# A change to a kernel

A Trainium2 kernel in raw Bass for eight cores. Each change is traced through the code before it is run; then its result is given, and at the end why.

## The inputs

From the reference program:

~~~python
D_MODEL = 1024
BATCH = 1
SEQ = 1024
DEPTH = 1
N_META = 16
D_RNN = 1280
LRU_BLOCKS = 10
LRU_BLOCK = D_RNN // LRU_BLOCKS
CONV_WIDTH = 4
LRU_C = 8.0
N_HEADS = 8
HEAD_DIM = 128
KV_RANK = 256
IDX_HEADS = 8
IDX_DIM = 64
TOPK_MAX = 256
Q_BLOCK = 128
D_FF = 4 * D_MODEL
DEEPNORM_ALPHA = (2.0 * DEPTH) ** 0.25
DEEPNORM_BETA = (8.0 * DEPTH) ** -0.25
LN_EPS = 1e-5
NEG_INF = -1e30
IN_SPLITS = (D_RNN, D_RNN, N_HEADS * HEAD_DIM, KV_RANK, IDX_HEADS * IDX_DIM, IDX_DIM, IDX_HEADS, D_MODEL, D_MODEL)
D_IN = sum(IN_SPLITS)
kernel_name = "hybrid_rglru_dsa_gated_deepnorm"
_drawn_inputs = setup_inputs
def setup_inputs(seed: int = 0) -> dict:
    key = jax.random.key(seed)
    ks = jax.random.split(key, 32)
    f32 = jnp.float32
    def nrm(k, shape, scale):
        return jax.random.normal(k, shape, f32) * scale
    u = jax.random.uniform(ks[10], (DEPTH, D_RNN), f32, 0.9, 0.999)
    a0 = u ** (1.0 / LRU_C)
    lam = jnp.log(a0) - jnp.log1p(-a0)
    return {
        "x": nrm(ks[0], (BATCH, SEQ, D_MODEL), 1.0),
        "meta_tokens": nrm(ks[1], (N_META, D_MODEL), 1.0),
        "ln_in_g": 1.0 + nrm(ks[2], (D_MODEL,), 0.02),
        "ln_in_b": nrm(ks[3], (D_MODEL,), 0.02),
        "w_in": nrm(ks[4], (DEPTH, D_MODEL, D_IN), D_MODEL ** -0.5),
        "conv_w": nrm(ks[5], (DEPTH, CONV_WIDTH, D_RNN), CONV_WIDTH ** -0.5),
        "conv_b": nrm(ks[6], (DEPTH, D_RNN), 0.02),
        "w_rg_a": nrm(ks[7], (DEPTH, LRU_BLOCKS, LRU_BLOCK, LRU_BLOCK), LRU_BLOCK ** -0.5),
        "b_rg_a": nrm(ks[8], (DEPTH, D_RNN), 0.02),
        "w_rg_x": nrm(ks[9], (DEPTH, LRU_BLOCKS, LRU_BLOCK, LRU_BLOCK), LRU_BLOCK ** -0.5),
        "b_rg_x": nrm(ks[11], (DEPTH, D_RNN), 0.02),
        "lru_lambda": lam,
        "kv_norm_g": 1.0 + nrm(ks[12], (DEPTH, KV_RANK), 0.02),
        "w_uk": nrm(ks[13], (DEPTH, N_HEADS, KV_RANK, HEAD_DIM), KV_RANK ** -0.5),
        "w_uv": nrm(ks[14], (DEPTH, N_HEADS, KV_RANK, HEAD_DIM), KV_RANK ** -0.5),
        "w_branch_a": nrm(ks[15], (DEPTH, D_RNN, D_MODEL), D_RNN ** -0.5),
        "w_branch_b": nrm(ks[16], (DEPTH, N_HEADS * HEAD_DIM, D_MODEL), (N_HEADS * HEAD_DIM) ** -0.5),
        "w_out": nrm(ks[17], (DEPTH, D_MODEL, D_MODEL), D_MODEL ** -0.5 * DEEPNORM_BETA),
        "ln1_g": 1.0 + nrm(ks[18], (DEPTH, D_MODEL), 0.02),
        "ln1_b": nrm(ks[19], (DEPTH, D_MODEL), 0.02),
        "w_up": nrm(ks[20], (DEPTH, D_MODEL, D_FF), D_MODEL ** -0.5),
        "b_up": nrm(ks[21], (DEPTH, D_FF), 0.02),
        "w_down": nrm(ks[22], (DEPTH, D_FF, D_MODEL), D_FF ** -0.5 * DEEPNORM_BETA),
        "b_down": nrm(ks[23], (DEPTH, D_MODEL), 0.02),
        "ln2_g": 1.0 + nrm(ks[24], (DEPTH, D_MODEL), 0.02),
        "ln2_b": nrm(ks[25], (DEPTH, D_MODEL), 0.02),
    }
def setup_inputs(seed=0):
    import zlib
    import numpy as np
    out = dict(_drawn_inputs(seed))
    spreads = {}
    factors = {'meta_tokens': 3.285,
     'conv_b': 2.818,
     'b_rg_a': 200.0,
     'b_rg_x': 64.0,
     'kv_norm_g': 8.0,
     'ln1_g': 2.785,
     'ln1_b': 2.688,
     'b_up': 4.592,
     'b_down': 19.037,
     'ln2_g': 23.186,
     'ln2_b': 22.849,
     'w_rg_a': 3.266}
    for name, (base, spread) in spreads.items():
        noise = np.random.default_rng([zlib.crc32(name.encode()), seed]).standard_normal(out[name].shape)
        drawn = base * np.exp(spread * noise) if base else spread * noise
        out[name] = __import__('jax').numpy.asarray(drawn.astype(out[name].dtype))
    for name, factor in factors.items():
        out[name] = (out[name] * factor).astype(out[name].dtype)
    return out
~~~

## The kernel

This version passes the check below. Parts that the changes do not touch are left out, as marked.

~~~python
from contextlib import ExitStack
import concourse.bass as bass
from concourse import mybir
F32 = mybir.dt.float32
F32R = mybir.dt.float32r
I32 = mybir.dt.int32
BF16 = mybir.dt.bfloat16
ALU = mybir.AluOpType
ACT = mybir.ActivationFunctionType
CORES = 8
P = 128
D = 1024
KC = D // P
S = 1024
META = 16
T = S + META
NT = S // P
OWN = P // CORES
D_RNN = 1280
NB = D_RNN // P
HEADS = 8
RANK = 256
RC = RANK // P
IDX_HEADS = 8
IDX_DIM = 64
N_KV = RANK + IDX_DIM + IDX_HEADS
TOPK = 256
D_FF = 4096
HALF = 512
BIAS_ROWS = (D_FF + D) // HALF
EPS = 1e-5
NEG = -1e30
ALPHA = 2.0 ** 0.25
SCALE = float(P) ** -0.5
IDX_SCALE = IDX_HEADS ** -0.5 * IDX_DIM ** -0.5
THIRD = 348
TP = 3 * THIRD
PAD = 3
PASSES = ((0, 0), (0, 1), (1, 0))
N_IN = NT + 2
ROWS = [P, META] + [P] * NT
COLS = [0, 0] + [META + P * i for i in range(NT)]
LEAD = 2
CHUNKS = NT + 1
KEYS = [META + P * (k + 1) for k in range(NT)]
UNIT = 2048
GATE_AT = KC * P
UNITS = [("qidx", i, UNIT) for i in range(2)] + [("kv", i, KC // 2 * N_KV) for i in range(2)]
UNITS += [("lru", b, (KC * P if b < NB else 0) + (2 * P if b >= 2 else 0)) for b in range(NB + 2)]
FIRST_TAIL = len(UNITS)
UNITS += [("q", i, UNIT) for i in range(4)] + [("g", i, UNIT) for i in range(2)] + [("uk", 0, UNIT)]
# ... lines 52 to 55 left out
NU = len(UNITS)
UNIT_OF = {(name, i): u for u, (name, i, _) in enumerate(UNITS)}
RING = 3
HT_SLOTS = 5
SLOTS = 2 * RING + HT_SLOTS
TAIL_SLOTS = list(range(2 * RING, SLOTS)) + [(FIRST_TAIL + n) % RING + RING * h for n in range(RING) for h in range(2)]
SLOT = [u % RING if u < FIRST_TAIL else TAIL_SLOTS[(u - FIRST_TAIL) % SLOTS] for u in range(NU)]
LRU_SPLIT = KC * P
IS_SPLIT = [not (name == "lru" and i >= NB) for name, i, _ in UNITS[:FIRST_TAIL]]
POOL_LOW = [u in (0, 2, 4) for u in range(FIRST_TAIL)]
ACC_UNITS = {"q0": ("q", 0, 2), "q1": ("q", 2, 2), "g0": ("g", 0, 2), "g1": ("g", 2, 2), "g2": ("g", 4, 1),
# ... lines 67 to 69 left out
def acc(name):
    return [("acc", name, i) for i in range(ACC_UNITS[name][2])]
def prob_rounds(k):
    chunks = list(range(1, k + 2)) + [0]
    return [chunks[c:c + 4] for c in range(0, len(chunks), 4)]
def tail_jobs():
    jobs = acc("q0") + acc("q1") + acc("g0") + [("turn", "q", m) for m in range(2)]
    jobs += [("turn", "c", m) for m in range(5)]
    jobs += [("turn", "absorb", m) for m in range(4)] + acc("g1") + [("turn", "g", 0)] + acc("g2")
    jobs += [("turn", "g", 1)] + [("turn", "g", 2)]
    fill = acc("ga0") + acc("ga1") + acc("ba") + acc("gb0") + acc("gb1")
    for s in range(NT + 2):
        jobs += [("score", s, 0)] if s < NT else []
        jobs += [fill.pop(0)] if fill else []
        if 1 <= s <= NT:
            jobs += [("turn", "prob", (s - 1, n)) for n in range(len(prob_rounds(s - 1)))]
            jobs += [fill.pop(0)] if fill else []
            jobs += [("weigh", s - 1, 0)]
        if s >= 2:
            jobs += [("turn", "o", s - 2)]
    jobs += fill + [("turn", "expand", m) for m in range(2)] + acc("bb") + [("turn", "mixed", m) for m in range(2)]
    jobs += acc("wo") + [("turn", "x1", m) for m in range(2)]
    for t in range(8):
        jobs += acc(f"up{t}") + ([("turn", "ff", t - 1)] if t else [])
    return jobs + [("turn", "ff", 7)] + acc("dn")
JOBS = tail_jobs()
ROUNDS = [j[1:] for j in JOBS if j[0] == "turn"]
ROUND_OF = [sum(j[0] == "turn" for j in JOBS[:n]) for n in range(len(JOBS))]
ACCS = []
for _j in JOBS:
    if _j[0] == "acc" and _j[1] not in ACCS:
        ACCS.append(_j[1])
ACC_BANKS = {}
for _n in ACCS:
    ACC_BANKS[_n] = (6, 7) if _n in ("ba", "bb", "wo", "dn") else (6 + int(_n[-1]) % 2,)
ACC_BY_ACT = [n for n in ACCS if n[0] in "qg"]
ACC_BY_DVE = [n for n in ACCS if n[0] not in "qg"]
def score_pieces(k):
    n = TP if k == NT - 1 else KEYS[k]
    pieces = -(-n // HALF)
    return pieces, n // pieces
def key_chunk(j):
    return (0, META) if j == 0 else (META + P * (j - 1), P)
def f32(ap):
    return ap.bitcast(F32)
def r32(ap):
    return ap.bitcast(F32R)
def refine_rsqrt(dve, var, sd, rs, tmp):
    dve.reciprocal(rs, sd)
    dve.drain()
    dve.scalar_tensor_tensor(out=tmp, in0=rs, scalar=rs, in1=var, op0=ALU.mult, op1=ALU.mult)
    dve.drain()
    dve.tensor_scalar(tmp, tmp, -0.5, 1.5, ALU.mult, ALU.add)
    dve.drain()
    dve.tensor_tensor(rs, rs, tmp, ALU.mult)
    dve.drain()
PARAMS = ("conv0", "conv1", "conv2", "conv3", "conv_b", "b_a", "b_x", "lam")
STEPS = NB + 3
EARLY_CHUNKS = 2
EARLY_JOBS = {NB: (0,), NB + 1: (1, 2), NB + 2: (3,)}
BITS = [(0, 0), (3, 0), (4, 0)] + [(2, 0)] * (NB - 3) + [(2, 3), (1, 3), (1, 0)]
def build_program(nc, io):
    es = ExitStack()
    def sb(name, shape, dt=F32):
        return es.enter_context(nc.sbuf_tensor(name, shape, dt))
    def sem(name):
        return nc.alloc_semaphore(name=name)
    ident = sb("ident", [P, P])
    unit_row = sb("unit_row", [P, NT, HEADS, OWN], BF16)
    par = sb("par", [P, len(PARAMS), NB])
    rate = sb("rate", [P, NB])
    lam_tmp = sb("lam_tmp", [P, 6, NB])
    lam_unit = sb("lam_unit", [P, NB], I32)
    core_id = sb("core_id", [1, 1], I32)
    qpos = sb("qpos", [P, 1])
    widx = sb("widx", [P, IDX_HEADS])
    eps = sb("eps", [P, 1])
    warm = sb("warm", [P, 1])
    zeros = sb("zeros", [P, KC, TP - T])
    stats = sb("stats", [P, N_IN, 2, 6])
    mv = sb("mv", [P, N_IN + 2, 2])
    var, sd, scale, tmp = (sb(n, [P, N_IN + 2]) for n in ("var", "sd", "scale", "tmp"))
    k_stats = sb("k_stats", [P, 6])
    k_mv = sb("k_mv", [P, CHUNKS, 2])
    c_ms = sb("c_ms", [P, CHUNKS])
    kv_sd = sb("kv_sd", [P, CHUNKS, 2])
    kv_rs = sb("kv_rs", [P, CHUNKS, 2])
    top, att_bias, total, inv = (sb(n, [P, NT]) for n in ("top", "att_bias", "total", "inv"))
    sel = {n: sb("sel_" + n, [P, 1], I32 if n in ("found", "bit", "cand", "neg", "more") else F32)
           for n in ("count", "rank", "rank_neg", "sign", "thr", "left", "found", "bit", "cand", "neg", "more")}
    h_own = sb("h_own", [P, D])
    maskb = sb("maskb", [P, TP], BF16)
    def region(name, columns):
        at = -(-nc.sbuf_base // 32) * 32
        sb(name, [P, columns])
        return at
    def at_columns(name, base, first, columns, dt=F32):
        return nc.alloc_sbuf_tensor_at(name, [P, columns], dt, offset=base + 4 * first)[:, :]
    B = PAD + TP + 1
    own_at = region("own_region", 2 * D)
    hTo = [at_columns(f"hTo{p}", own_at, D * p, D, F32R).rearrange("p (c n) -> p c n", c=KC) for p in range(2)]
    hTo_whole = at_columns("hTo_whole", own_at, 0, D).rearrange("p (c n) -> p c n", c=KC)
    ring_at = region("ring_region", 2 * RING * UNIT)
    select_at = region("select_region", T + T // 2)
    ctok_at = region("ctok_region", CHUNKS * RANK)
    hsel_at = region("hsel_region", NB * P)
    ht = region("ht_region", 2 * KC * TP)
    work = region("work_region", 13 * B)
    land = [at_columns(f"land{s}", ring_at, UNIT * s, UNIT) for s in range(2 * RING)]
    land += [at_columns(f"land{2 * RING + s}", ht, UNIT * s, UNIT) for s in range(HT_SLOTS)]
    slot_low = [at_columns(f"slot_low{s}", ring_at, UNIT * s, UNIT, F32R) for s in range(RING)]
    slot_high = [at_columns(f"slot_high{s}", ring_at, UNIT * (RING + s), UNIT, F32R) for s in range(RING)]
    ctok = at_columns("ctok", ctok_at, 0, CHUNKS * RANK).rearrange("p (j r) -> p j r", j=CHUNKS)
    hsel = at_columns("hsel", hsel_at, 0, NB * P).rearrange("p (b n) -> p b n", b=NB)
    hT = [t.rearrange("p (c t) -> p c t", c=KC) for t in (
        at_columns(f"hT{p}", ht, KC * TP * p, KC * TP, F32R) for p in range(2))]
# ... lines 186 to 234 left out
    ps = es.enter_context(nc.psum_tensor("ps", [P, 8, HALF], F32))
    def turned_input(n):
        return ps[:, 2 * (n % 2):2 * (n % 2) + 2, :].rearrange("p b (c n) -> p (b c) n", c=4)[:, :, 0:ROWS[n]]
    ps_qidx = ps[:, 6, :]
    ps_key = ps[:, 7, :]
    def ps_kv(j):
        return ps[0:key_chunk(j)[1], 4 + j % 2, :]
    ps_x = ps[:, 0:3, 0:THIRD]
    ps_gate = ps[:, 3:6, 0:THIRD]
    def thirds(ap):
        return ap.rearrange("p (c n) -> p c n", c=3)
    def ps_turn(m):
        return ps[:, 3 + m % 2, :]
    def ps_score(k):
        n, w = score_pieces(k)
        return ps[:, 0:n, 0:w]
# ... lines 251 to 266 left out
    cbias_ready, logits, relu_ready, summed = (sem(n) for n in ("cbias_ready", "logits", "relu_ready", "summed"))
    (x_done, x_evicted, conv_done, r_done, r_ready, i_done, i_ready, x_gated, decayed,
     folded, root_ready, driven, selected) = (sem(n) for n in (
         "x_done", "x_evicted", "conv_done", "r_done", "r_ready", "i_done", "i_ready", "x_gated", "decayed", "folded", "root_ready", "driven", "selected"))
    mask_ready, own_whole = sem("mask_ready"), sem("own_whole")
    acc_by_act, acc_by_dve, turned, t_evicted, g_folded = (sem(n) for n in (
# ... lines 273 to 278 left out
    def loads_of(u):
        return SLOT[:u + 1].count(SLOT[u])
    def uses_of(u):
        return sum(name != "lru" for name, _, _ in UNITS[:u + 1])
    def wait_slot(eng, u):
        before = [v for v in range(u) if SLOT[v] == SLOT[u] or (SLOT[u] < 2 * RING and v < FIRST_TAIL
                                                                and SLOT[v] == SLOT[u] - RING)]
        if not before and SLOT[u] >= RING:
            eng.wait_ge(x_done, NB)
        elif before and UNITS[before[-1]][0] == "lru":
            b = UNITS[before[-1]][1]
            eng.wait_ge(*((x_done, b + 1) if b < 2 else (i_done, b - 1)))
        elif before:
            eng.wait_ge(u_used, uses_of(before[-1]))
    def wait_low(eng, u):
        count = sum(IS_SPLIT[v] and POOL_LOW[v] == POOL_LOW[u] for v in range(u + 1))
        eng.wait_ge(u_low_pool if POOL_LOW[u] else u_low_dve, count)
    def raw(u):
        return land[SLOT[u]][:, 0:UNITS[u][2]]
    def split_columns(u):
        return LRU_SPLIT if UNITS[u][0] == "lru" else UNITS[u][2]
    def high(u):
        return slot_high[SLOT[u]][:, 0:split_columns(u)]
    def low(u):
        return slot_low[SLOT[u]][:, 0:split_columns(u)]
    def wait_loaded(eng, u):
        eng.wait_ge(u_loaded[SLOT[u]], 16 * loads_of(u))
    def split_high(act, u):
        wait_loaded(act, u)
        act.activation(high(u), raw(u)[:, 0:split_columns(u)], ACT.Copy).then_inc(u_high, 1)
    def split_low(eng, u):
        eng.wait_ge(u_high, sum(IS_SPLIT[:u + 1]))
        eng.tensor_tensor(low(u), raw(u)[:, 0:split_columns(u)], f32(high(u)), ALU.subtract).then_inc(
            u_low_pool if POOL_LOW[u] else u_low_dve, 1)
    def unit(name, i):
        u = UNIT_OF[name, i]
        return high(u), low(u)
    def wait_round(eng, m):
        if ROUNDS[m][0] == "g":
            eng.wait_ge(g_folded, sum(kind == "g" for kind, _ in ROUNDS[:m + 1]))
        else:
            eng.wait_ge(t_evicted, sum(kind != "g" for kind, _ in ROUNDS[:m + 1]))
    def own_columns(ap):
        return ap.rearrange("p (k j) -> p k j", j=OWN)
    def round_parts(m):
        kind, n = ROUNDS[m]
        bank = ps_turn(m)
# ... lines 326 to 337 left out
        if kind == "prob":
# ... lines 339 to 342 left out
            if full:
                js = slice(full[0], full[-1] + 1)
                out.append((four[:, 0:len(full), :], into[:, js, :]))
            if 0 in chunks:
                out.append((four[0:META, len(full), :], into[0:META, 0, :]))
            return out
        if kind == "o":
# ... lines 350 to 353 left out
    def c_chunks(n):
        return [j for j in (2 * n, 2 * n + 1) if j < CHUNKS]
    def g_blocks(n):
        return range(4 * n, min(4 * n + 4, NB))
    def last_prob(k):
        return max(m for m, (kind, n) in enumerate(ROUNDS) if kind == "prob" and n[0] == k)
    def round_of_o(k):
        return ROUNDS.index(("o", k))
    def last_round(kind):
        return max(m for m, r in enumerate(ROUNDS) if r[0] == kind)
    def acc_end(name):
        family, first, n = ACC_UNITS[name]
        return uses_of(UNIT_OF[family, first + n - 1])
    def wait_acc_read(pe, name):
        if name in ACC_BY_ACT:
            pe.wait_ge(acc_by_act, ACC_BY_ACT.index(name) + 1)
        else:
            pe.wait_ge(acc_by_dve, ACC_BY_DVE.index(name) + 1)
# ... lines 372 to 374 left out
        def load_unit(u):
            wait_slot(sp, u)
            sp.dma_start(raw(u), io["weights"][u, :, 0:UNITS[u][2]]).then_inc(u_loaded[SLOT[u]], 16)
# ... lines 378 to 413 left out
    def _(act):
        def root(n):
            rows = slice(0, ROWS[n])
            act.wait_ge(var_ready, n + 1)
            act.activation(sd[rows, n:n + 1], var[rows, n:n + 1], ACT.Sqrt).then_inc(sd_ready, 1)
        def input_high(n):
            act.wait_ge(h_turned, n + 1)
            if n == 1:
                act.wait_ge(zeroed, 1)
            dst = hTo[0][:, :, :] if n == 0 else hT[0][:, :, COLS[n]:COLS[n] + ROWS[n]]
            act.activation(dst, turned_input(n), ACT.Copy).then_inc(h_high, 1)
        def kv_squares(j):
            n = key_chunk(j)[1]
            act.wait_ge(kv_done, j + 1)
            if j >= 1:
                act.wait_ge(kv_squared, j)
            act.activation(sq_out[0:n, :], ps_kv(j)[:, 0:RANK], ACT.Square, scale=RANK ** -0.5,
                           accum_out=c_ms[0:n, j:j + 1]).then_inc(kv_squared, 1)
        def kv_roots(j):
            n = key_chunk(j)[1]
            act.wait_ge(kv_squared, j + 1)
            act.wait_ge(kv_var, j + 1)
            act.activation(kv_sd[0:n, j, 0:1], c_ms[0:n, j:j + 1], ACT.Sqrt, bias=eps[0:n, :])
            act.activation(kv_sd[0:n, j, 1:2], k_mv[0:n, j, 1:2], ACT.Sqrt, bias=eps[0:n, :]).then_inc(kv_sd_ready, 1)
        def key_high(j):
            at, n = key_chunk(j)
            act.wait_ge(k_turned, j + 3)
            act.activation(kT2[0][:, at:at + n], ps_key[:, 0:n], ACT.Copy).then_inc(k_high, 1)
        def query_high():
            act.wait_ge(u_used, uses_of(UNIT_OF["qidx", 1]))
            act.activation(r32(q_tok[:, :, 0:IDX_DIM]), ps_qidx.rearrange("p (h n) -> p h n", h=IDX_HEADS),
                           ACT.Copy).then_inc(qidx_high, 1)
        def query_stack(m):
            act.wait_ge(k_turned, m + 1)
            act.activation(qs[:, 4 * m:4 * m + 4, :], ps_key.rearrange("p (h n) -> p h n", n=P),
                           ACT.Copy).then_inc(qs_ready, 1)
# ... lines 450 to 475 left out
        for h in range(IDX_HEADS):
# ... lines 477 to 482 left out
            act.activation(relu[h % 2][:, 2 * THIRD:T], ps[:, 5, 0:T - 2 * THIRD], ACT.Relu).then_inc(relu_ready, 1)
        def tail_job(n):
            kind, name, i = JOBS[n]
            m = ROUND_OF[n]
            if kind == "acc" and i == ACC_UNITS[name][2] - 1 and name in ACC_BY_ACT:
                act.wait_ge(u_used, acc_end(name))
                t, src, by = int(name[-1]), ps[:, ACC_BANKS[name][0], :], 1.0
                if name[0] == "q":
                    dst, func = q_own[:, HALF * t:HALF * t + HALF], ACT.Copy
                elif name[:2] == "ga":
                    dst, func, by = tanh_a[:, HALF * t:HALF * t + HALF], ACT.Tanh, 0.5
                elif name[:2] == "gb":
                    dst, func, by = tanh_b[:, HALF * t:HALF * t + HALF], ACT.Tanh, 0.5
                else:
                    w = min(HALF, D_RNN - HALF * t)
                    dst, func, src = g_own[:, 0:w], ACT.Gelu_apprx_tanh, src[:, 0:w]
                    if t >= 1:
                        act.wait_ge(turned, ROUNDS.index(("g", t - 1)) + 1)
                act.activation(dst, src, func, scale=by).then_inc(acc_by_act, 1)
            elif kind == "turn":
                if name != "g":
                    act.wait_ge(turned, m + 1)
                    if name == "c" and i == 0:
                        act.wait_ge(selected, NB)
                    if name == "prob" and i[0] >= 2 and i[1] == 0:
                        act.wait_ge(weighed, i[0] - 1)
                    func = ACT.Square if name == "ff" else ACT.Copy
                    for src, dst in round_parts(m):
                        last = act.activation(dst, src, func, scale=0.5 if name == "mixed" else 1.0)
                    last.then_inc(t_evicted, 1)
                if name == "mixed" and i == 1:
                    act.wait_ge(mixed_ready, 2)
                    act.dma_start(mlp_bias[0:BIAS_ROWS, :], io["mlp_bias"]).then_inc(late_loaded["mlp_bias"], 16)
                    for const, dst in (("ln1_g", ln1_g), ("ln1_b", ln1_b)):
                        act.dma_start(dst, io[const].partition_broadcast(P)).then_inc(late_loaded[const], 16)
            elif kind == "score":
                k = name
                pieces, w = score_pieces(k)
                act.wait_ge(biased, k + 1)
                if k >= 2:
                    act.wait_ge(turned, last_prob(k - 2) + 1)
                act.activation(prob[k % 2][:, 0:pieces * w].rearrange("p (c n) -> p c n", c=pieces), ps_score(k),
                               ACT.Exp, bias=att_bias[:, k:k + 1], scale=SCALE,
                               accum_out=total[:, k:k + 1]).then_inc(exped, 1)
            elif kind == "weigh":
                k = name
                act.wait_ge(weighed, k + 1)
                act.wait_ge(inv_ready, k + 1)
                if k >= 1:
                    act.wait_ge(turned, round_of_o(k - 1) + 1)
                act.activation(o_row, ps_weigh, ACT.Copy, scale=inv[:, k:k + 1]).then_inc(o_ready, 1)
            if kind == "acc" and i == ACC_UNITS[name][2] - 1 and name in ("wo", "dn"):
                v = 1 if name == "wo" else 2
                act.activation(warm[:, :], eps[:, :], ACT.Sqrt)
                act.wait_ge(var1, v)
                act.activation(sd[:, N_IN + v - 1:N_IN + v], var[:, N_IN + v - 1:N_IN + v], ACT.Sqrt).then_inc(sd1, 1)
        def column(name, b):
            return par[:, PARAMS.index(name), b:b + 1]
        for b in range(STEPS):
            gr, gi = b - 2, b - 3
            if 1 <= b <= NB:
                act.wait_ge(x_done, b)
                if b >= 2:
                    act.wait_ge(conv_done, b - 1)
                else:
                    act.wait_ge(summed, IDX_HEADS)
                    act.wait_ge(par_loaded, 16)
                act.activation(thirds(x_pad[:, PAD:PAD + TP]), ps_x, ACT.Copy)
                if b >= 4:
                    act.wait_ge(x_gated, b - 3)
                act.activation(thirds(conv[(b - 1) % 3]), ps_x, ACT.Identity, bias=column("conv_b", b - 1),
                               scale=column("conv3", b - 1)).then_inc(x_evicted, 1)
            if gi >= 0:
                act.wait_ge(i_done, gi + 1)
                if gi >= 1:
                    act.wait_ge(driven, gi)
                act.activation(thirds(i_gate), ps_gate, ACT.Tanh, bias=column("b_x", gi), scale=0.5).then_inc(i_ready, 1)
                act.wait_ge(folded, gi + 1)
                act.activation(th, th, ACT.Sqrt, scale=-0.25).then_inc(root_ready, 1)
            if b == STEPS - 1:
                tail_job(0)
                tail_job(1)
            if b + 2 < NB:
                split_high(act, UNIT_OF["lru", b + 2])
            if 0 <= gr < NB:
                act.wait_ge(r_done, gr + 1)
                if gr == 0:
                    act.wait_ge(rate_ready, 1)
                act.drain()
                act.activation(thirds(r_gate), ps_gate, ACT.Tanh, bias=column("b_a", gr), scale=0.5).then_inc(r_ready, 1)
                act.drain()
                if gr >= 1:
                    act.wait_ge(selected, gr)
                half = rate[:, gr:gr + 1]
                act.activation(a_dec, r_gate, ACT.Exp, scale=half, bias=half)
                act.activation(th, r_gate, ACT.Tanh, scale=half, bias=half)
                act.drain()
                act.activation(hid, a_dec, ACT.Square).then_inc(decayed, 1)
            if b == 1:
                act.wait_ge(lam_neg, 1)
                act.activation(lam_tmp[:, 1, :], lam_tmp[:, 0, :], ACT.Exp).then_inc(lam_exp, 1)
                act.wait_ge(lam_plus, 1)
                act.activation(lam_tmp[:, 3, :], lam_tmp[:, 2, :], ACT.Ln).then_inc(lam_log, 1)
        for n in range(2, len(JOBS)):
            tail_job(n)
        for e in range(2):
            half = slice(HALF * e, HALF * e + HALF)
            act.wait_ge(x1_ready, 3 + e)
            act.dma_start(io["out"][:, half], x1[:, half]).then_inc(stored, 16)
    @block.vector
    def _(dve):
        dve.memset(eps[:, :], EPS).then_inc(eps_ready, 1)
        dve.memset(zeros[:, :, :], 0.0)
        dve.drain()
        for p in range(2):
            last = dve.tensor_copy(hT[p][:, :, T:TP], zeros[:, :, :])
        last.then_inc(zeroed, 1)
        dve.memset(ctok[:, 0, :], 0.0)
        dve.memset(maskb[:, T:TP], NEG)
        def statistics(n):
            rows = slice(0, ROWS[n])
            dve.wait_ge(x_loaded[n], 16)
            for c in range(2):
                dve.bn_stats(stats[rows, n, c, :], xin[n][rows, HALF * c:HALF * c + HALF])
            dve.drain()
            dve.bn_aggr(mv[rows, n, :], stats[rows, n, :, :])
            dve.drain()
            dve.tensor_tensor(var[rows, n:n + 1], mv[rows, n, 1:2], eps[rows, :], ALU.add).then_inc(var_ready, 1)
        def normalise(n):
            rows, c = slice(0, ROWS[n]), slice(n, n + 1)
            if n == 0:
                dve.wait_ge(gain_loaded, 16)
                dve.wait_ge(shift_loaded, 16)
            dve.scalar_tensor_tensor(out=xin[n][rows, :], in0=xin[n][rows, :], scalar=mv[rows, n, 0:1],
                                     in1=gain[rows, :], op0=ALU.subtract, op1=ALU.mult)
            dve.wait_ge(sd_ready, n + 1)
            refine_rsqrt(dve, var[rows, c], sd[rows, c], scale[rows, c], tmp[rows, c])
            out = h_own[:, :] if n == 0 else xin[n][rows, :]
            dve.scalar_tensor_tensor(out=out, in0=xin[n][rows, :], scalar=scale[rows, c], in1=shift_in[rows, :],
                                     op0=ALU.mult, op1=ALU.add).then_inc(h_ready, 1)
        def input_low(n):
            dve.wait_ge(h_high, n + 1)
            cols = slice(COLS[n], COLS[n] + ROWS[n])
            hi, lo = (hTo[p][:, :, :] if n == 0 else hT[p][:, :, cols] for p in range(2))
            dve.tensor_tensor(lo, turned_input(n), f32(hi), ALU.subtract).then_inc(h_low, 1)
        def query_low():
            dve.wait_ge(qidx_high, 1)
            dve.tensor_tensor(r32(q_tok[:, :, IDX_DIM:P]), ps_qidx.rearrange("p (h n) -> p h n", h=IDX_HEADS),
                              q_tok[:, :, 0:IDX_DIM], ALU.subtract).then_inc(qidx_low, 1)
        def key_statistics(j):
            n = key_chunk(j)[1]
            dve.wait_ge(kv_squared, j + 1)
            dve.bn_stats(k_stats[0:n, :], ps_kv(j)[:, RANK:RANK + IDX_DIM])
            dve.drain()
            dve.bn_aggr(k_mv[0:n, j, :], k_stats[0:n, :]).then_inc(kv_var, 1)
        def key_norm(j):
            n = key_chunk(j)[1]
            dve.wait_ge(kv_sd_ready, j + 1)
# ... lines 641 to 653 left out
        def key_low(j):
            at, n = key_chunk(j)
            dve.wait_ge(k_high, j + 1)
            dve.tensor_tensor(kT2[1][:, at:at + n], ps_key[:, 0:n], f32(kT2[0][:, at:at + n]),
                              ALU.subtract).then_inc(k_low, 1)
# ... lines 659 to 696 left out
        def select_setup():
            dve.tensor_scalar(junk, scores, 0.0, 0.0, ALU.is_ge, ALU.add, accum_out=sel["count"][:, :])
            dve.memset(sel["rank_neg"][:, :], float(T - TOPK + 1))
            dve.memset(sel["rank"][:, :], float(TOPK))
            dve.memset(sel["found"][:, :], 0)
            dve.memset(sel["bit"][:, :], 1 << 30)
            dve.drain()
            dve.tensor_scalar(sel["neg"][:, :], sel["count"][:, :], float(TOPK), None, ALU.is_lt)
            dve.tensor_scalar(sel["sign"][:, :], sel["count"][:, :], float(TOPK), None, ALU.is_ge)
            dve.drain()
            dve.copy_predicated(sel["rank"][:, :], sel["neg"][:, :], sel["rank_neg"][:, :])
            dve.tensor_scalar(sel["sign"][:, :], sel["sign"][:, :], 2.0, -1.0, ALU.mult, ALU.add)
            dve.drain()
            dve.tensor_scalar(scores, scores, sel["sign"][:, 0:1], None, ALU.mult)
            dve.drain()
        def select_bit():
            dve.tensor_tensor(sel["cand"][:, :], sel["found"][:, :], sel["bit"][:, :], ALU.bitwise_or)
            dve.drain()
            dve.tensor_scalar(junk, scores, f32(sel["cand"][:, 0:1]), 0.0, ALU.is_ge, ALU.add,
                              accum_out=sel["count"][:, :])
            dve.tensor_scalar(sel["bit"][:, :], sel["bit"][:, :], 1, None, ALU.logical_shift_right)
            dve.drain()
            dve.tensor_tensor(sel["more"][:, :], sel["count"][:, :], sel["rank"][:, :], ALU.is_ge)
            dve.drain()
            dve.copy_predicated(sel["found"][:, :], sel["more"][:, :], sel["cand"][:, :])
            dve.drain()
# ... lines 723 to 732 left out
        def mask_ties():
            dve.tensor_tensor_scan(order, equal, equal, 0.0, ALU.add, ALU.max)
            dve.drain()
            dve.scalar_tensor_tensor(out=equal, in0=order, scalar=sel["left"][:, 0:1], in1=equal, op0=ALU.is_le,
                                     op1=ALU.mult)
            dve.drain()
        def mask_write():
            dve.tensor_tensor(order, above, equal, ALU.add)
            dve.drain()
            dve.tensor_scalar(order, order, -1.0, -NEG, ALU.add, ALU.mult)
            dve.drain()
            dve.tensor_tensor(maskb[:, 0:T], order, maskb[:, 0:T], ALU.min).then_inc(mask_ready, 1)
        def column(name, b):
            return par[:, PARAMS.index(name), b:b + 1]
        dve.wait_ge(core_loaded, 16)
        core = dve.value_load(core_id[0:1, 0:1], min_val=0, max_val=CORES - 1)
# ... lines 749 to 756 left out
        def recur(g):
            dve.wait_ge(i_ready, g + 1)
            dve.scalar_tensor_tensor(out=i_gate, in0=i_gate, scalar=1.0, in1=conv[g % 3], op0=ALU.add,
                                     op1=ALU.mult).then_inc(x_gated, 1)
            dve.drain()
            dve.wait_ge(root_ready, g + 1)
            dve.tensor_tensor(th, th, i_gate, ALU.mult).then_inc(driven, 1)
            dve.drain()
            dve.tensor_tensor_scan(hid, a_dec, th, 0.0, ALU.mult, ALU.add)
            dve.drain()
            state = hid[:, META:T].rearrange("p (k c j) -> p k c j", k=NT, c=CORES)
            dve.tensor_copy(own_columns(hsel[:, g, :]), state[:, :, bass.ds(core, 1), :].rearrange(
                "p k c j -> p k (c j)")).then_inc(selected, 1)
# ... lines 770 to 787 left out
        def two_banks(ap):
            return ap.rearrange("p (b n) -> p b n", b=2)
        def tail_job(n):
            kind, name, i = JOBS[n]
            m = ROUND_OF[n]
            if kind == "acc" and i == ACC_UNITS[name][2] - 1 and name in ACC_BY_DVE:
                dve.wait_ge(u_used, acc_end(name))
                banks = ps[:, ACC_BANKS[name][0]:ACC_BANKS[name][-1] + 1, :]
                if name == "ba":
                    dve.wait_ge(acc_by_act, ACC_BY_ACT.index("ga1") + 1)
                    dve.scalar_tensor_tensor(out=two_banks(y_a), in0=two_banks(tanh_a), scalar=1.0, in1=banks, op0=ALU.add,
                                             op1=ALU.mult).then_inc(acc_by_dve, 1)
                elif name == "bb":
                    dve.wait_ge(acc_by_act, ACC_BY_ACT.index("gb1") + 1)
                    for e in range(2):
                        half = slice(HALF * e, HALF * e + HALF)
                        last = dve.scalar_tensor_tensor(out=mixed[:, half], in0=tanh_b[:, half], scalar=1.0,
                                                        in1=banks[:, e, :], op0=ALU.add, op1=ALU.mult)
                        if e == 1:
                            last.then_inc(acc_by_dve, 1)
                        dve.drain()
                        dve.tensor_tensor(mixed[:, half], mixed[:, half], y_a[:, half], ALU.add).then_inc(mixed_ready, 1)
                elif name == "wo":
                    dve.scalar_tensor_tensor(out=two_banks(res), in0=two_banks(h_own[:, :]), scalar=ALPHA, in1=banks,
                                             op0=ALU.mult, op1=ALU.add).then_inc(acc_by_dve, 1)
                    dve.drain()
                    finish_norm(0, res, ("ln1_g", ln1_g), ("ln1_b", ln1_b), x1)
                elif name == "dn":
                    dve.scalar_tensor_tensor(out=two_banks(res), in0=two_banks(x1), scalar=ALPHA, in1=banks,
                                             op0=ALU.mult, op1=ALU.add).then_inc(acc_by_dve, 1)
                    dve.drain()
                    finish_norm(1, res, ("ln2_g", ln2_g), ("ln2_b", ln2_b), x1)
                else:
                    t = int(name[2:])
                    if t >= 2:
                        dve.wait_ge(turned, ROUNDS.index(("ff", t - 2)) + 1)
                    dve.tensor_scalar(ff[t % 2], banks[:, 0, :], 0.0, None, ALU.max).then_inc(acc_by_dve, 1)
            elif kind == "turn":
                if name == "g":
                    dve.wait_ge(turned, m + 1)
                    bl = g_blocks(i)
                    own = hsel[:, bl[0]:bl[-1] + 1, :]
                    src = ps_turn(m).rearrange("p (c n) -> p c n", n=P)[:, 0:len(bl), :]
                    dve.tensor_tensor(own, src, own, ALU.mult).then_inc(g_folded, 1)
                elif name == "c" and i == 0:
                    dve.tensor_copy(cT[:, :, T:TP], zeros[:, 0:RC, :]).then_inc(zeroed, 1)
            elif kind == "score":
                k = name
                dve.wait_ge(scored, k + 1)
                dve.tensor_reduce(top[:, k:k + 1], ps_score(k), mybir.AxisListType.XY, ALU.max)
                dve.drain()
                dve.tensor_scalar(att_bias[:, k:k + 1], top[:, k:k + 1], -SCALE, None, ALU.mult).then_inc(biased, 1)
            elif kind == "weigh":
                k = name
                dve.wait_ge(exped, k + 1)
                dve.reciprocal(inv[:, k:k + 1], total[:, k:k + 1]).then_inc(inv_ready, 1)
        def decay_rate():
            dve.wait_ge(par_loaded, 16)
            lam = par[:, PARAMS.index("lam"), :]
            dve.tensor_scalar(lam_tmp[:, 5, :], lam, -1.0, None, ALU.mult)
            dve.drain()
            dve.tensor_tensor(lam_tmp[:, 0, :], lam_tmp[:, 5, :], lam, ALU.min).then_inc(lam_neg, 1)
            dve.wait_ge(lam_exp, 1)
            dve.tensor_scalar(lam_tmp[:, 2, :], lam_tmp[:, 1, :], 1.0, None, ALU.add).then_inc(lam_plus, 1)
            dve.wait_ge(lam_log, 1)
            dve.tensor_scalar(lam_tmp[:, 4, :], lam_tmp[:, 2, :], -1.0, 1e-30, ALU.add, ALU.max)
            dve.tensor_scalar(lam_unit[:, :], lam_tmp[:, 2, :], 1.0, None, ALU.is_equal)
            dve.drain()
            dve.reciprocal(lam_tmp[:, 2, :], lam_tmp[:, 4, :])
            dve.drain()
            dve.tensor_tensor(lam_tmp[:, 2, :], lam_tmp[:, 2, :], lam_tmp[:, 1, :], ALU.mult)
            dve.drain()
            dve.tensor_tensor(lam_tmp[:, 3, :], lam_tmp[:, 3, :], lam_tmp[:, 2, :], ALU.mult)
            dve.drain()
            dve.copy_predicated(lam_tmp[:, 3, :], lam_unit[:, :], lam_tmp[:, 1, :])
            dve.drain()
            dve.scalar_tensor_tensor(out=lam_tmp[:, 3, :], in0=lam_tmp[:, 5, :], scalar=0.0, in1=lam_tmp[:, 3, :],
                                     op0=ALU.max, op1=ALU.add)
            dve.drain()
            dve.tensor_scalar(rate[:, :], lam_tmp[:, 3, :], -4.0, None, ALU.mult)
            first, last = PARAMS.index("b_a"), PARAMS.index("b_x")
            dve.tensor_scalar(par[:, first:last + 1, :], par[:, first:last + 1, :], 0.5, None, ALU.mult).then_inc(rate_ready, 1)
        for b in range(STEPS):
            gr, gi = b - 2, b - 3
            if 1 <= b <= NB:
                convolve(b - 1)
            if 0 <= gi < NB - 1:
                recur(gi)
            if b + 1 < NB:
                split_low(dve, UNIT_OF["lru", b + 1])
            if b == 1:
                decay_rate()
                select_setup()
            for _ in range(BITS[b][0]):
                select_bit()
            if gi == NB - 1:
                recur(gi)
            if 0 <= gr < NB:
                dve.wait_ge(decayed, gr + 1)
                dve.scalar_tensor_tensor(out=th, in0=hid, scalar=1.0, in1=th, op0=ALU.add,
                                         op1=ALU.mult).then_inc(folded, 1)
            for _ in range(BITS[b][1]):
                select_bit()
        for n in range(len(JOBS)):
            tail_job(n)
            if JOBS[n] == ("turn", "c", 0):
                mask_above()
            if JOBS[n] == ("turn", "c", 2):
                mask_ties()
            if JOBS[n] == ("turn", "c", 4):
                mask_write()
    @block.tensor
    def _(pe):
        def product(out, stationary, moving, start, stop):
            for n_pass, (a, b) in enumerate(PASSES):
                last = pe.matmul(out, stationary[a], moving[b], start=start and n_pass == 0, stop=stop and n_pass == 2)
            return last
        def turn_input(n):
            rows = ROWS[n]
            src = h_own[:, :] if n == 0 else xin[n][0:rows, :]
            pe.wait_ge(h_ready, n + 1)
            if n >= 2:
                pe.wait_ge(h_low, n - 1)
            for c in range(KC):
                last = pe.transpose(turned_input(n)[:, c, :], src[:, P * c:P * c + P], ident[0:rows, 0:rows])
            last.then_inc(h_turned, 1)
        def index_queries():
            pe.wait_ge(h_low, 1)
            w = IDX_HEADS * IDX_DIM // 2
            for i in range(2):
                wait_low(pe, UNIT_OF["qidx", i])
                for c in range(KC):
                    last = product(ps_qidx[:, w * i:w * i + w], [hTo[p][:, c, :] for p in range(2)],
                                   [x[:, w * c:w * c + w] for x in unit("qidx", i)], c == 0, c == KC - 1)
                last.then_inc(u_used, 1)
        def kv_unit(c, cols):
            hi, lo = unit("kv", c // (KC // 2))
            at = N_KV * (c % (KC // 2))
            return [x[:, at + cols.start:at + cols.stop] for x in (hi, lo)]
        def keys(j):
            at, n = key_chunk(j)
            pe.wait_ge(h_low, j + 2)
            if j == 0:
                wait_low(pe, UNIT_OF["kv", 0])
                wait_low(pe, UNIT_OF["kv", 1])
            if j >= 2:
                pe.wait_ge(k_ready, j - 1)
            for c in range(KC):
                last = product(ps_kv(j)[:, 0:RANK + IDX_DIM], [hT[p][:, c, at:at + n] for p in range(2)],
                               kv_unit(c, slice(0, RANK + IDX_DIM)), c == 0, c == KC - 1)
            last.then_inc(kv_done, 1)
        def index_weights():
            pe.wait_ge(qidx_low, 1)
            for c in range(KC):
                last = product(ps[:, 6, 0:IDX_HEADS], [hTo[p][:, c, :] for p in range(2)],
                               kv_unit(c, slice(RANK + IDX_DIM, N_KV)), c == 0, c == KC - 1)
            last.then_inc(widx_done, 1)
        def turn_queries(m):
            pe.wait_ge(qidx_low, 1)
            if m:
                pe.wait_ge(qs_ready, m)
            for e in range(4):
                last = pe.transpose(ps_key[:, P * e:P * e + P], q_tok[:, 4 * m + e, :], ident[:, :])
            last.then_inc(k_turned, 1)
        def turn_keys(j):
            n = key_chunk(j)[1]
            pe.wait_ge(k_ready, j + 1)
            if j == 0:
                pe.wait_ge(qs_ready, 2)
            else:
                pe.wait_ge(k_low, j)
            pe.transpose(ps_key[:, 0:n], k_tok[0:n, :], ident[0:n, 0:n]).then_inc(k_turned, 1)
        pe.wait_ge(id_ready, 1)
        def recurrent_input(b, c):
            w = [x[:, P * c:P * c + P] for x in unit("lru", b)]
            for n_pass, (wa, xb) in enumerate(PASSES):
                for q in range(3):
                    last = pe.matmul(ps[:, q, 0:THIRD], w[wa], hT[xb][:, c, THIRD * q:THIRD * q + THIRD],
                                     start=c == 0 and n_pass == 0, stop=c == KC - 1 and n_pass == 2)
            return last
# ... lines 968 to 999 left out
        def gate(g, which):
            at = (GATE_AT if g + 2 < NB else 0) + P * which
            w = raw(UNIT_OF["lru", g + 2])[:, at:at + P]
            for q in range(3):
                last = pe.matmul(ps[:, 3 + q, 0:THIRD], w, conv[g % 3][:, THIRD * q:THIRD * q + THIRD],
                                 start=True, stop=True)
            return last
        def input_half(b, half):
            for c in range(KC // 2 * half, KC // 2 * half + KC // 2):
                if b > 0 or c >= EARLY_CHUNKS:
                    last = recurrent_input(b, c)
                if b == 0:
                    logits_of(c)
            return last
        def add_bias(bank, row):
            pe.matmul(ps[:, bank, :], ident[0:BIAS_ROWS, row:row + 1].broadcast_to([BIAS_ROWS, P]),
                      mlp_bias[0:BIAS_ROWS, :], start=True, stop=False)
        def wide(name, i):
            family, first, parts = ACC_UNITS[name]
            x = x1T if family == "up" else hTo_whole
            if name == "q0" and i == 0:
                pe.wait_ge(own_whole, 1)
            n, w = (KC // 2, HALF) if parts == 2 else (KC, HALF // 2)
            if family == "up" and i == 0:
                add_bias(ACC_BANKS[name][0], first // 2)
            weights = raw(UNIT_OF[family, first + i])
            for c in range(n):
                k = n * i + c
                last = pe.matmul(ps[:, ACC_BANKS[name][0], 0:w], x[:, k, :], weights[:, w * c:w * c + w],
                                 start=k == 0 and family != "up", stop=k == KC - 1)
            return last
        def long(name, i):
            family, first, parts = ACC_UNITS[name]
            x = {"ba": hsel, "bb": oT, "wo": mixT, "dn": ffT}[name]
            if name == "dn" and i == 0:
                for q in range(2):
                    add_bias(6 + q, D_FF // HALF + q)
            weights = raw(UNIT_OF[family, first + i])
            for c in range(2):
                k = 2 * i + c
                for q in range(2):
                    at = D * c + HALF * q
                    last = pe.matmul(ps[:, 6 + q, :], x[:, k, :], weights[:, at:at + HALF],
                                     start=k == 0 and name != "dn", stop=k == 2 * parts - 1)
            return last
        def accumulate(name, i):
            family, first, parts = ACC_UNITS[name]
            u = UNIT_OF[family, first + i]
            if i == 0:
                for before in ACCS[max(0, ACCS.index(name) - 2):ACCS.index(name)]:
                    if set(ACC_BANKS[before]) & set(ACC_BANKS[name]):
                        wait_acc_read(pe, before)
                if name == "up0":
                    pe.wait_ge(late_loaded["mlp_bias"], 16)
                if name in ("ba", "bb", "wo") or family == "up":
                    wait_round(pe, last_round({"ba": "g", "bb": "expand", "wo": "mixed", "up": "x1"}[family]))
            if name == "dn" and i % 2 == 0:
                wait_round(pe, ROUNDS.index(("ff", i // 2)))
            wait_loaded(pe, u)
            last = wide(name, i) if len(ACC_BANKS[name]) == 1 else long(name, i)
            last.then_inc(u_used, 2 if UNITS[u - 1][0] in ("uk", "uv") else 1)
        def turn(m, kind, n):
            if m >= 2:
                wait_round(pe, m - 2)
            bank = ps_turn(m)
            def flip(slot, src, rows=P, cols=P):
                return pe.transpose(bank[0:cols, P * slot:P * slot + rows], src, ident[0:rows, 0:rows])
            if kind in ("q", "g"):
                pe.wait_ge(acc_by_act, ACC_BY_ACT.index(f"{kind}{n}") + 1)
                for e in range(4 if kind == "q" else len(g_blocks(n))):
                    at = P * (4 * n + e) if kind == "q" else P * e
                    last = flip(e, (q_own if kind == "q" else g_own)[:, at:at + P])
            elif kind == "c":
                for e, j in enumerate(c_chunks(n)):
                    rows = key_chunk(j)[1]
                    for r in range(RC):
                        last = flip(RC * e + r, ctok[0:rows, j, P * r:P * r + P], rows)
            elif kind == "absorb":
                if n == 0:
                    wait_round(pe, last_round("q"))
                    wait_loaded(pe, UNIT_OF["uk", 0])
                for e in range(2):
                    h = 2 * n + e
                    for r in range(RC):
                        at = RANK * h + P * r
                        out = RANK * e + P * r
                        last = pe.matmul(bank[:, out:out + P], raw(UNIT_OF["uk", 0])[:, at:at + P], qT[:, h, :],
                                         start=True, stop=True)
            elif kind == "prob":
                k, part_of = n
                if part_of == 0:
                    pe.wait_ge(exped, k + 1)
                for e, j in enumerate(prob_rounds(k)[part_of]):
                    at, w = key_chunk(j)
                    last = flip(e, prob[k % 2][:, at:at + w], P, w)
            elif kind == "o":
                pe.wait_ge(o_ready, n + 1)
                for r in range(RC):
                    last = flip(r, o_row[:, P * r:P * r + P])
            elif kind == "expand":
                if n == 0:
                    wait_round(pe, last_round("o"))
                    wait_loaded(pe, UNIT_OF["uv", 0])
                for e in range(4):
                    h = 4 * n + e
                    for r in range(RC):
                        at = (HEADS * r + h) * P
                        last = pe.matmul(bank[:, P * e:P * e + P], raw(UNIT_OF["uv", 0])[:, at:at + P],
                                         lat[:, r, :, h, :], start=r == 0, stop=r == RC - 1)
            else:
                src = {"mixed": mixed, "x1": x1, "ff": ff[n % 2]}[kind]
                if kind == "ff":
                    pe.wait_ge(acc_by_dve, ACC_BY_DVE.index(f"up{n}") + 1)
                else:
                    pe.wait_ge(mixed_ready if kind == "mixed" else x1_ready, n + 1)
                for e in range(4):
                    at = P * e if kind == "ff" else P * (4 * n + e)
                    last = flip(e, src[:, at:at + P])
            last.then_inc(turned, 1)
# ... lines 1119 to 1136 left out
        def weigh(k):
# ... lines 1138 to 1143 left out
            last.then_inc(weighed, 1)
        def tail_job(n):
            kind, name, i = JOBS[n]
            if kind == "acc":
                accumulate(name, i)
            elif kind == "turn":
                turn(ROUND_OF[n], name, i)
            elif kind == "score":
                score(name)
            elif kind == "weigh":
                weigh(name)
        for b in range(STEPS):
            gr, gi = b - 2, b - 3
            if gi >= 0:
                pe.wait_ge(r_ready, gi + 1)
                gate(gi, 1).then_inc(i_done, 1)
            if b < NB:
                wait_low(pe, UNIT_OF["lru", b])
                if b >= 1:
                    pe.wait_ge(x_evicted, b)
                input_half(b, 0)
            elif b < NB + 2:
                wait_loaded(pe, UNIT_OF["lru", b])
            if 0 <= gr < NB:
                pe.wait_ge(conv_done, gr + 1)
                if gr >= 1:
                    pe.wait_ge(i_ready, gr)
                else:
                    pe.wait_ge(relu_ready, IDX_HEADS)
                gate(gr, 0).then_inc(r_done, 1)
            if b < NB:
                input_half(b, 1).then_inc(x_done, 1)
            for n in EARLY_JOBS.get(b, ()):
                tail_job(n)
        for n in range(EARLY_JOBS[STEPS - 1][-1] + 1, len(JOBS)):
            tail_job(n)
    es.close()
def layout(inputs):
    import numpy as np
    v = {n: np.asarray(a) for n, a in inputs.items()}
    widths = (D_RNN, D_RNN, HEADS * P, RANK, IDX_HEADS * IDX_DIM, IDX_DIM, IDX_HEADS, D, D)
    start = [sum(widths[:n]) for n in range(len(widths) + 1)]
    w_in = v["w_in"][0]
    x_lru, g_lru, w_q, w_c, w_qi, w_ki, w_wi, w_ga, w_gb = (w_in[:, a:b] for a, b in zip(start, start[1:]))
    gates = np.concatenate([v["w_rg_a"][0], v["w_rg_x"][0]], axis=2)
    w_kv = np.concatenate([w_c, w_ki, w_wi], axis=1)
    def rows(w):
        return w.reshape(-1, P, w.shape[1]).transpose(1, 0, 2).reshape(P, -1)
    def tile_half(w, i):
        w = w[:, HALF * (i // 2):HALF * (i // 2) + HALF]
        return rows(w) if w.shape[1] < HALF else rows(w[D // 2 * (i % 2):D // 2 * (i % 2) + D // 2])
    def row_pair(w, i):
        return rows(w[2 * P * i:2 * P * i + 2 * P])
    def recurrence(b):
        parts = [rows(x_lru[:, P * b:P * b + P])] if b < NB else []
        return np.concatenate(parts + ([gates[b - 2]] if b >= 2 else []), axis=1)
    half = IDX_HEADS * IDX_DIM // 2
# ... lines 1201 to 1216 left out
    return {
        "x": v["x"][0], "meta": v["meta_tokens"], "weights": weights,
        "ln_in_g": v["ln_in_g"], "ln_in_b": v["ln_in_b"], "kv_norm_g": v["kv_norm_g"][0],
        "lru_params": np.ascontiguousarray(np.stack(params).reshape(len(params), NB, P).transpose(2, 0, 1)),
        "mlp_bias": np.concatenate([v["b_up"][0], v["b_down"][0]]).reshape(-1, HALF),
        "ln1_g": v["ln1_g"][0], "ln1_b": v["ln1_b"][0],
# ... lines 1223 to 1225 left out
def kernel(**inputs):
# ... lines 1227 to 1233 left out
    for core in range(CORES):
# ... lines 1235 to 1238 left out
    io = {n: nc.dram_tensor(f"in_{n}", a.shape, mybir.dt.from_np(a.dtype), kind="ExternalInput").ap()
          for n, a in maps[0].items()}
    io["out"] = nc.dram_tensor("out_0", (P, D), F32, kind="ExternalOutput").ap()
# ... lines 1242 to 1246 left out
~~~

## The check

Each version is built for the chip and then run in the instruction-level simulator with its race detector on. The run must end, and the outputs must be finite and agree with the reference within bounds. A version can fail by a data race, a semaphore race, a deadlock, NaN or inf, wrong values, a read of memory that it has not written, or a refusal by the build. The simulator fills memory that was never written with NaN and refuses most reads of bytes that still belong to an earlier tile.

## Change 1, to the kernel above

~~~diff
--- before.py
+++ after.py
@@ -126,8 +126,9 @@
 PARAMS = ("conv0", "conv1", "conv2", "conv3", "conv_b", "b_a", "b_x", "lam")
 STEPS = NB + 3
 EARLY_CHUNKS = 2
-EARLY_JOBS = {NB: (0,), NB + 1: (1, 2), NB + 2: (3,)}
-BITS = [(0, 0), (3, 0), (4, 0)] + [(2, 0)] * (NB - 3) + [(2, 3), (1, 3), (1, 0)]
+EARLY_JOBS = {NB: (0, 1), NB + 1: (2, 3), NB + 2: (4, 5)}
+EARLY_EVICTS = {NB + 1: (0, 1), NB + 2: (2, 3)}
+BITS = [0, 3, 4] + [3] * (NB - 2) + [0, 0]
 def build_program(nc, io):
     es = ExitStack()
     def sb(name, shape, dt=F32):
@@ -559,9 +560,6 @@
                 act.activation(thirds(i_gate), ps_gate, ACT.Tanh, bias=column("b_x", gi), scale=0.5).then_inc(i_ready, 1)
                 act.wait_ge(folded, gi + 1)
                 act.activation(th, th, ACT.Sqrt, scale=-0.25).then_inc(root_ready, 1)
-            if b == STEPS - 1:
-                tail_job(0)
-                tail_job(1)
             if b + 2 < NB:
                 split_high(act, UNIT_OF["lru", b + 2])
             if 0 <= gr < NB:
@@ -578,12 +576,14 @@
                 act.activation(th, r_gate, ACT.Tanh, scale=half, bias=half)
                 act.drain()
                 act.activation(hid, a_dec, ACT.Square).then_inc(decayed, 1)
+            for n in EARLY_EVICTS.get(b, ()):
+                tail_job(n)
             if b == 1:
                 act.wait_ge(lam_neg, 1)
                 act.activation(lam_tmp[:, 1, :], lam_tmp[:, 0, :], ACT.Exp).then_inc(lam_exp, 1)
                 act.wait_ge(lam_plus, 1)
                 act.activation(lam_tmp[:, 3, :], lam_tmp[:, 2, :], ACT.Ln).then_inc(lam_log, 1)
-        for n in range(2, len(JOBS)):
+        for n in range(4, len(JOBS)):
             tail_job(n)
         for e in range(2):
             half = slice(HALF * e, HALF * e + HALF)
@@ -878,7 +878,7 @@
             if b == 1:
                 decay_rate()
                 select_setup()
-            for _ in range(BITS[b][0]):
+            for _ in range(BITS[b]):
                 select_bit()
             if gi == NB - 1:
                 recur(gi)
@@ -886,8 +886,6 @@
                 dve.wait_ge(decayed, gr + 1)
                 dve.scalar_tensor_tensor(out=th, in0=hid, scalar=1.0, in1=th, op0=ALU.add,
                                          op1=ALU.mult).then_inc(folded, 1)
-            for _ in range(BITS[b][1]):
-                select_bit()
         for n in range(len(JOBS)):
             tail_job(n)
             if JOBS[n] == ("turn", "c", 0):
@@ -1061,6 +1059,8 @@
         def turn(m, kind, n):
             if m >= 2:
                 wait_round(pe, m - 2)
+            elif m == 0:
+                pe.wait_ge(i_ready, NB)
             bank = ps_turn(m)
             def flip(slot, src, rows=P, cols=P):
                 return pe.transpose(bank[0:cols, P * slot:P * slot + rows], src, ident[0:rows, 0:rows])
~~~

### Trace

1. Hunks in order.
 - Constants: `EARLY_JOBS` becomes `{10: (0, 1), 11: (2, 3), 12: (4, 5)}`, new `EARLY_EVICTS = {11: (0, 1), 12: (2, 3)}`, and `BITS` becomes a flat list.
 - ACT: `tail_job(0)` and `tail_job(1)` leave the middle of step 12.
 - ACT: a loop over `EARLY_EVICTS` is added after the `decayed` block, and the final loop starts at 4. This touches banks 6 and 7, `q_own`, `u_used`, `acc_by_act`.
 - DVE: `BITS[b]` is read as one number, and the bits after `folded` are gone (`sel`, `junk`, `scores`).
 - PE: `turn` gains `pe.wait_ge(i_ready, NB)` for m == 0 (banks 3 and 4).

2. Bit counts. NB = 10 and STEPS = 13. The old sum is 3 + 4 + 7*2 + 5 + 4 + 1 = 31. The new list `[0, 3, 4] + [3] * 8 + [0, 0]` has 3 + 8 + 2 = 13 entries and sums to 7 + 24 = 31. `sel["bit"]` starts at `1 << 30`, so 31 calls reach bit 0. The first calls are at b = 1, after `select_setup()`. The last are at b = 10, ahead of `mask_above` in the tail. Closed.

3. Do the moved bits meet other data in new places? At steps 3 to 10 the same call site runs 3 times (it ran 2 times at steps 3 to 9, and 2 plus 3 at step 10). No call stands at a site that had none. `select_bit` waits on nothing and increments nothing, and its operands are `sel`, `scores` and `junk`. Each dependent pair has a `dve.drain()` between, including the last `copy_predicated`. The pair with no drain is the count over `cand` and the shift of `bit`, which share no operand. Closed.

4. Job numbers. `JOBS` starts q0.0, q0.1, q1.0, q1.1, g0.0, g0.1, then turn q 0 and turn q 1. PE runs 0, 1 at b = 10; 2, 3 at b = 11; 4, 5 at b = 12; then from `EARLY_JOBS[12][-1] + 1` = 6. ACT runs 0, 1 at b = 11; 2, 3 at b = 12; then from 4. No job is skipped or doubled. On ACT, jobs 0 and 2 emit nothing because i is not the last part. DVE still walks all jobs and has none for q or g accumulations.

5. Weights for the earlier PE jobs. FIRST_TAIL = 2 + 2 + 12 = 16. Units 16 to 19 are q, 20 and 21 are g. `TAIL_SLOTS` is 6, 7, 8, 9, 10, 1, 4, 2, 5, 0, 3. Units 16 to 20 lie in slots 6 to 10 and wait `x_done` >= 10, incremented by PE at b = 9. Unit 21 lies in slot 1, whose last earlier user is unit 13, lru 9. Its wait is `(i_done, 8)`, given by `gate(7, 1)` at the start of b = 10. PE needs unit 17 at b = 10, 19 at b = 11, and 21 at b = 12. Each load's condition is met by PE instructions earlier than the job that needs it. Units 14 and 15 wait `i_done` 6 and 7, met at b = 8 and 9. The order of the SP queue is in lines left out; the printed waits show no cycle.

6. Banks 6 and 7. q0 uses bank 6, q1 bank 7, g0 bank 6. Bank 6 is first written at b = 10 and bank 7 at b = 11, at the same steps as before. Job 1 now follows job 0 directly in bank 6, and the flags stay `start=k == 0` with k running 0 to 7, so accumulation is intact.
 At b = 12, g0.0 calls `wait_acc_read(pe, "q0")`, that is `acc_by_act` >= 1. ACT gives this in step 11, job 1. While ACT reads bank 6 at b = 11, PE may write bank 7, a different bank. While ACT reads bank 7 at b = 12, PE may write bank 6, also different. For g0.0 against the q0 read, the wait closes it.

7. Can the waits form a cycle?
 - ACT at b = 11 waits `i_done` 9, `folded` 9, `r_done` 10 and `selected` 9, then `u_used` >= `acc_end("q0")` = uses_of(17) = 6. PE gives that at the end of b = 10, before `r_done` 10.
 - PE at b = 12 waits `r_ready` 10, given by ACT at b = 11 ahead of the eviction, then `acc_by_act` 1, given by that eviction.
 - ACT at b = 12 waits `i_done` 10, from PE at the start of b = 12 before job 4, then `folded` 10 from DVE at b = 11, which needs only `decayed` 10.
 - ACT's job 3 waits `u_used` >= 8, from PE at b = 11.

 No wait points forward to its own dependant.

8. Turn banks against the gate banks. `ps_turn(m)` is bank 3 + m % 2 and `ps_gate` is banks 3 to 5. The last gate read is `i_gate` at ACT b = 12. Formerly turn q 0 waited `acc_by_act` 1, incremented after that read. Now `acc_by_act` 1 comes at b = 11, before it, so that order is lost. Could PE transpose into bank 3 during the Tanh read? The new line `pe.wait_ge(i_ready, NB)` waits for the tenth increment. `i_ready` rises once for each gi = 0..9, and the tenth sits on the gi = 9 activation itself. The Trainium skill's PSUM page says that an update attached to an engine instruction fires on completion. Turn 1 in bank 4 follows m = 0 on the PE queue. The wait cannot hang: it needs `i_done` 10, which PE issued at b = 12. Closed by that line.

9. `q_own` is written earlier: q0's half at ACT b = 11, before `i_gate` for g = 9. Its address is in the lines left out. Could it share bytes with a live work buffer?
 - `i_gate`, `th`, `a_dec`, `hid` and `conv[0]` are all read by `recur(9)` after `i_ready` 10. The old eviction waited for none of those reads, so sharing with any of them would already have been an unordered pair in the version that passes.
 - `conv[2]` and `conv[1]` serve g = 8 and 7. ACT at b = 11 waited `selected` 9, after `recur(8)` on DVE, and `i_done` 9 for PE's reads.
 - `x_pad` was last used by `convolve(9)`; `r_done` 10 follows PE's wait on `conv_done` 10.
 - `r_gate` is last read by ACT itself, with an `act.drain()` after.
 - `hT` was last read at `x_done` 10, waited at ACT b = 10.

 Every visible candidate is either excluded or finished. The q1 half is written after the b = 12 root, with nothing of the loop after it on ACT, the same place in the stream as before.

10. Neighbours of the removed block. At b = 12 the old `tail_job(1)` stood between root and loop end; job 3 now stands there. `tail_job(0/1)` at b = 11 comes after `hid`'s Square, which shares no visible operand with a copy of bank 6. `Copy` from PSUM to SBUF is legal on ACT.

11. Later turns. Turn q 0 waits `acc_by_act` 1, turn q 1 waits 2, turn g 0 waits by index; the increment order q0, q1, g0 is unchanged. Turn m >= 2 still calls `wait_round(m - 2)`. `c` turns read `ctok`, untouched. ACT's wait `selected` 10 before the first c eviction stays. The g0 eviction waits `u_used` for unit 21, on an ACT queue already past `i_done` 10. Job 5 adds 1 because the unit before it is a g unit.

12. Weighing. No fault is found. The riskiest new access is turn q 0's transpose into bank 3 against the last `i_gate` read, closed by `pe.wait_ge(i_ready, NB)`. The next is the earlier `q_own` write, closed by `act.wait_ge(selected, gr)` at gr = 9 and the exclusions of step 9. Remaining doubt is the unseen SP order and `q_own` address. The forecast is that the version passes.

Verdict before the run: it passes the check (chance of passing: 92 in 100).

### Result

The version passed the check. It also gave the right result on a Trainium2 chip.

## Why change 1 passed

A near version failed with a data race:

~~~text
PsumBankConflict: PSUM bank conflict (core 0): Activation READ(ps) and the earlier PE WRITE(ps) both use PSUM bank 3, partitions 0-31, and nothing orders them: the earlier instruction is PE instruction #1240 and engine Activation is only synchronized with PE instructions through #1229.
Prior Instruction I-3324 :  PE Matmult out=[dt.float32@ps_set+1792:[[4096, 128], [1, 128]]] in=[dt.float32@ident_set:[[128, 128], [1, 128]], dt.float32@q_own_110_set+256:[[1024, 128], [1, 128]]] start_tensor_calc=True stop_tensor_calc=True is_transpose=True tile_size=(128, 128) tile_position=(0, 0) 
[cut]
~~~

From that version to this one:

~~~diff
--- before.py
+++ after.py
@@ -1060,4 +1060,6 @@
             if m >= 2:
                 wait_round(pe, m - 2)
+            elif m == 0:
+                pe.wait_ge(i_ready, NB)
             bank = ps_turn(m)
             def flip(slot, src, rows=P, cols=P):
~~~

The version holds because each moved job still has its waits and turn q 0 has the new `i_ready` wait. The easiest place to break was bank 3. `ps_gate` is `ps[:, 3:6, 0:THIRD]` and `ps_turn(0)` is bank 3. The last gate read is the ACT Tanh into `i_gate` for gi = 9, in step 12.

In the old order `tail_job(1)` followed that read on ACT, so the `acc_by_act` wait in turn q 0 also covered it. The change evicts q0 at the end of step 11, ahead of the read, so that wait no longer does. `elif m == 0: pe.wait_ge(i_ready, NB)` replaces it: the tenth `i_ready` increment sits on that very Tanh, and the PSUM page says engine-attached updates fire on completion.

The near version differs by that line alone. Its message names an Activation read of `ps` and a PE transpose of `q_own` at `ps_set+1792`, both in bank 3. The offset is 1536 + 256, the third flip of turn q 0. Activation was synchronised with PE only through #1229, before the transpose #1240. The Activation instruction is cut from the message, but the code leaves only the gi = 9 Tanh: ACT's reads of bank 3 ahead of the q0 eviction are ordered by `acc_by_act` 1, and its reads after the loop wait for `turned`.

The 31 selection bits are also preserved: 3 + 4 + 8*3.

The trace in hindsight. The forecast was right, and step 8 decided it: it found the order that the early eviction removes and closed it with the new `i_ready` wait, which the near version's conflict confirms.

Step 3's counts are right: the old list has NB - 3 = 7 entries of `(2, 0)`, steps 3 to 9, then `(2, 3)` at step 10, and "No call stands at a site that had none" also holds. 

Steps 5 and 9 rested partly on left-out lines, the SP order and the address of `q_own`. The pass settles both in the simulator, and the chip run gave right values.

To carry over. When an eviction moves ahead of another read on the same engine, check which waits on its semaphore also covered that read, and whether the next writer of that PSUM bank still waits for it.
